# Retimed weight, operand and output-weight prefetch across the seven-product retention projection, with its staging-buffer assignment

A Trainium2 kernel in Tile, reviewed for correctness before it was run.

## The reference

~~~python
import math
import jax, jax.numpy as jnp
from jax import lax
import numpy as np
D_MODEL = 1024
BATCH = 1
SEQ = 1024
DEPTH = 1
GRID_W = 64
CTX_LEN = 256
NA_HEADS = 8
NA_HEAD_DIM = 64
NA_WIN_H = 8
NA_WIN_W = 16
RET_HEADS = 4
RET_QK_DIM = 128
RET_V_DIM = 256
RET_CHUNK = 128
D_FF = int(math.ceil(8 * D_MODEL / 3 / 128)) * 128
CONV_W = 3
ROPE_BASE = 10000.0
EPS = 1e-6
NA_W = NA_HEADS * NA_HEAD_DIM
RET_QK_W = RET_HEADS * RET_QK_DIM
RET_V_W = RET_HEADS * RET_V_DIM
IN_SPLITS = [NA_W, NA_W, NA_W, RET_QK_W, RET_QK_W, RET_V_W, RET_V_W, D_MODEL, D_MODEL]
IN_COLS = sum(IN_SPLITS)
IN_OFFSETS = [int(o) for o in np.cumsum(IN_SPLITS)[:-1]]
kernel_name = "hybrid_natten_retention_convffn_dit"
def _rmsnorm(x, g):
    xf = x.astype(jnp.float32)
    y = xf * lax.rsqrt(jnp.mean(xf * xf, axis=-1, keepdims=True) + EPS)
    return y.astype(x.dtype) * g
def _modulate(h, shift, scale):
    return h * (1.0 + scale) + shift
def _heads(t, n_heads):
    b, n, _ = t.shape
    return t.reshape(b, n, n_heads, -1).transpose(0, 2, 1, 3)
def _merge_heads(t):
    b, h, n, d = t.shape
    return t.transpose(0, 2, 1, 3).reshape(b, n, h * d)
def _rope_axis(t, pos):
    nf = t.shape[-1] // 2
    inv = ROPE_BASE ** (-jnp.arange(nf, dtype=jnp.float32) / nf)
    ang = pos.astype(jnp.float32)[:, None] * inv[None, :]
    cos = jnp.cos(ang).astype(t.dtype)
    sin = jnp.sin(ang).astype(t.dtype)
    t1, t2 = t[..., :nf], t[..., nf:]
    return jnp.concatenate([t1 * cos - t2 * sin, t1 * sin + t2 * cos], axis=-1)
def _rope2d(t, rows, cols):
    half = t.shape[-1] // 2
    return jnp.concatenate([_rope_axis(t[..., :half], rows), _rope_axis(t[..., half:], cols)], axis=-1)
def _na_latent(q, k, v, kc, vc, rpb):
    b, h, n_rows, w, hd = q.shape
    kh = min(NA_WIN_H, n_rows)
    kw = NA_WIN_W
    cols = np.arange(w)
    c_start = np.clip(cols - kw // 2, 0, w - kw)
    cidx = c_start[:, None] + np.arange(kw)[None, :]
    dc = cidx - cols[:, None] + (NA_WIN_W - 1)
    qs = q * (hd ** -0.5)
    def row_block(r):
        r_start = jnp.clip(r - kh // 2, 0, n_rows - kh)
        kb = lax.dynamic_slice_in_dim(k, r_start, kh, axis=2)
        vb = lax.dynamic_slice_in_dim(v, r_start, kh, axis=2)
        k_win = kb[:, :, :, cidx]
        v_win = vb[:, :, :, cidx]
        q_row = lax.dynamic_index_in_dim(qs, r, axis=2, keepdims=False)
        dr = r_start + jnp.arange(kh) - r + (NA_WIN_H - 1)
        bias = rpb[:, dr[None, :, None], dc[:, None, :]]
        s_loc = jnp.einsum('bhqd,bhiqjd->bhqij', q_row, k_win) + bias[None]
        s_loc = s_loc.reshape(b, h, w, kh * kw)
        s_ctx = jnp.einsum('bhqd,bhcd->bhqc', q_row, kc)
        p = jax.nn.softmax(jnp.concatenate([s_loc, s_ctx], axis=-1).astype(jnp.float32), axis=-1).astype(v.dtype)
        p_loc = p[..., :kh * kw].reshape(b, h, w, kh, kw)
        p_ctx = p[..., kh * kw:]
        return (jnp.einsum('bhqij,bhiqjd->bhqd', p_loc, v_win)
                + jnp.einsum('bhqc,bhcd->bhqd', p_ctx, vc))
    out = lax.map(row_block, jnp.arange(n_rows))
    return out.transpose(1, 2, 0, 3, 4)
def _na_context(qc, kc, vc):
    s = jnp.einsum('bhqd,bhkd->bhqk', qc * (qc.shape[-1] ** -0.5), kc)
    p = jax.nn.softmax(s.astype(jnp.float32), axis=-1).astype(vc.dtype)
    return jnp.einsum('bhqk,bhkd->bhqd', p, vc)
def _ret_scan(q, k, v, log_g, s0, strict):
    b, h, n, dk = q.shape
    dv = v.shape[-1]
    L = RET_CHUNK
    nc = n // L
    lg = log_g.astype(jnp.float32)
    pos = jnp.arange(L, dtype=jnp.float32)
    diff = pos[:, None] - pos[None, :]
    keep = (diff > 0) if strict else (diff >= 0)
    dmat = jnp.where(keep[None], jnp.exp(lg[:, None, None] * jnp.maximum(diff, 0.0)[None]), 0.0).astype(q.dtype)
    xi = jnp.exp(lg[:, None] * (pos + 1.0)[None]).astype(q.dtype)[None, :, :, None]
    zeta = jnp.exp(lg[:, None] * (L - 1.0 - pos)[None]).astype(q.dtype)[None, :, :, None]
    g_chunk = jnp.exp(lg * L).astype(q.dtype)[None, :, None, None]
    def to_chunks(t):
        return t.reshape(b, h, nc, L, t.shape[-1]).transpose(2, 0, 1, 3, 4)
    def step(state, qkv):
        qc, kc, vc = qkv
        scores = jnp.einsum('bhld,bhmd->bhlm', qc, kc) * dmat
        out = (jnp.einsum('bhlm,bhmv->bhlv', scores, vc)
               + jnp.einsum('bhld,bhdv->bhlv', qc, state) * xi)
        state = g_chunk * state + jnp.einsum('bhmd,bhmv->bhdv', kc * zeta, vc)
        return state, out
    s_fin, outs = lax.scan(step, s0, (to_chunks(q), to_chunks(k), to_chunks(v)))
    return outs.transpose(1, 2, 0, 3, 4).reshape(b, h, n, dv), s_fin
def _bi_retention(q, k, v, lg_f, lg_b, s_f, s_b):
    o_f, sf = _ret_scan(q, k, v, lg_f, s_f, False)
    o_b, sb = _ret_scan(jnp.flip(q, 2), jnp.flip(k, 2), jnp.flip(v, 2), lg_b, s_b, True)
    return o_f + jnp.flip(o_b, 2), sf, sb
def _ret_output(o, g):
    of = o.astype(jnp.float32)
    mu = jnp.mean(of, axis=-1, keepdims=True)
    var = jnp.mean(jnp.square(of - mu), axis=-1, keepdims=True)
    on = ((of - mu) * lax.rsqrt(var + EPS)).astype(o.dtype)
    return _merge_heads(on) * jax.nn.silu(g)
def _merge(o_na, o_ret, gate_na, gate_ret, w_proj_na, w_proj_ret, w_out):
    merged = jax.nn.sigmoid(gate_na) * (o_na @ w_proj_na) + jax.nn.sigmoid(gate_ret) * (o_ret @ w_proj_ret)
    return merged @ w_out
def _conv_ffn(h, w_up, conv_w, conv_b, w_down):
    u = h @ w_up
    n = u.shape[1]
    pad = CONV_W // 2
    up = jnp.pad(u, ((0, 0), (pad, pad), (0, 0)))
    u = sum(up[:, i:i + n] * conv_w[i] for i in range(CONV_W)) + conv_b
    a, val = jnp.split(u, 2, axis=-1)
    return (jax.nn.silu(a) * val) @ w_down
def setup_inputs(seed: int = 0) -> dict:
    key = jax.random.key(seed)
    ks = jax.random.split(key, 20)
    def nrm(k, shape, s):
        return jax.random.normal(k, shape, jnp.float32) * s
    base_decay = jnp.asarray(np.log(1.0 - 2.0 ** (-5.0 - np.arange(RET_HEADS))), jnp.float32)
    return {
        "x": nrm(ks[0], (BATCH, SEQ, D_MODEL), 1.0),
        "c": nrm(ks[1], (BATCH, D_MODEL), 1.0),
        "ctx": nrm(ks[2], (BATCH, CTX_LEN, D_MODEL), 1.0),
        "c_ctx": nrm(ks[3], (D_MODEL,), 1.0),
        "w_ada": nrm(ks[4], (DEPTH, D_MODEL, 6 * D_MODEL), 0.5 * D_MODEL ** -0.5),
        "b_ada": nrm(ks[5], (DEPTH, 6 * D_MODEL), 0.01),
        "norm1_g": 1.0 + nrm(ks[6], (DEPTH, D_MODEL), 0.01),
        "w_in": nrm(ks[7], (DEPTH, D_MODEL, IN_COLS), D_MODEL ** -0.5),
        "na_rpb": nrm(ks[8], (DEPTH, NA_HEADS, 2 * NA_WIN_H - 1, 2 * NA_WIN_W - 1), 0.1),
        "ret_log_decay_fwd": base_decay[None] * (1.0 + nrm(ks[9], (DEPTH, RET_HEADS), 0.05)),
        "ret_log_decay_bwd": base_decay[None] * (1.0 + nrm(ks[10], (DEPTH, RET_HEADS), 0.05)),
        "w_proj_na": nrm(ks[11], (DEPTH, NA_W, D_MODEL), NA_W ** -0.5),
        "w_proj_ret": nrm(ks[12], (DEPTH, RET_V_W, D_MODEL), RET_V_W ** -0.5),
        "w_out": nrm(ks[13], (DEPTH, D_MODEL, D_MODEL), D_MODEL ** -0.5),
        "norm2_g": 1.0 + nrm(ks[14], (DEPTH, D_MODEL), 0.01),
        "w_up": nrm(ks[15], (DEPTH, D_MODEL, 2 * D_FF), D_MODEL ** -0.5),
        "conv_w": nrm(ks[16], (DEPTH, CONV_W, 2 * D_FF), CONV_W ** -0.5),
        "conv_b": nrm(ks[17], (DEPTH, 2 * D_FF), 0.01),
        "w_down": nrm(ks[18], (DEPTH, D_FF, D_MODEL), D_FF ** -0.5),
        "final_norm_g": 1.0 + nrm(ks[19], (D_MODEL,), 0.01),
    }
def reference(x, c, ctx, c_ctx, w_ada, b_ada, norm1_g, w_in, na_rpb, ret_log_decay_fwd,
              ret_log_decay_bwd, w_proj_na, w_proj_ret, w_out, norm2_g, w_up, conv_w, conv_b,
              w_down, final_norm_g):
    b, n, _ = x.shape
    n_rows = n // GRID_W
    t = jnp.arange(n)
    rows = t // GRID_W
    cols = t % GRID_W
    c_silu = jax.nn.silu(c)[:, None, :]
    cctx_silu = jax.nn.silu(c_ctx)[None, :]
    for l in range(DEPTH):
        last = l == DEPTH - 1
        sh1, sc1, g1, sh2, sc2, g2 = jnp.split(c_silu @ w_ada[l] + b_ada[l], 6, axis=-1)
        csh1, csc1, cg1, csh2, csc2, cg2 = jnp.split(cctx_silu @ w_ada[l] + b_ada[l], 6, axis=-1)
        hx = _modulate(_rmsnorm(x, norm1_g[l]), sh1, sc1)
        hc = _modulate(_rmsnorm(ctx, norm1_g[l]), csh1, csc1)
        (xq, xk, xv, xrq, xrk, xrv, xrg, xga, xgb) = jnp.split(hx @ w_in[l], IN_OFFSETS, axis=-1)
        (cq, ck, cv, crq, crk, crv, crg, cga, cgb) = jnp.split(hc @ w_in[l], IN_OFFSETS, axis=-1)
        kc_na, vc_na = _heads(ck, NA_HEADS), _heads(cv, NA_HEADS)
        grid = lambda tt: _heads(tt, NA_HEADS).reshape(b, NA_HEADS, n_rows, GRID_W, NA_HEAD_DIM)
        o_na = _na_latent(grid(xq), grid(xk), grid(xv), kc_na, vc_na, na_rpb[l])
        o_na = _merge_heads(o_na.reshape(b, NA_HEADS, n, NA_HEAD_DIM))
        rk_scale = RET_QK_DIM ** -0.5
        qc_r, kc_r, vc_r = _heads(crq, RET_HEADS), _heads(crk, RET_HEADS) * rk_scale, _heads(crv, RET_HEADS)
        s_zero = jnp.zeros((b, RET_HEADS, RET_QK_DIM, RET_V_DIM), x.dtype)
        o_ret_c, s_f, s_b = _bi_retention(qc_r, kc_r, vc_r, ret_log_decay_fwd[l], ret_log_decay_bwd[l], s_zero, s_zero)
        q_r = _rope2d(_heads(xrq, RET_HEADS), rows, cols)
        k_r = _rope2d(_heads(xrk, RET_HEADS), rows, cols) * rk_scale
        o_ret_x, _, _ = _bi_retention(q_r, k_r, _heads(xrv, RET_HEADS), ret_log_decay_fwd[l], ret_log_decay_bwd[l], s_f, s_b)
        o_ret = _ret_output(o_ret_x, xrg)
        x = x + g1 * _merge(o_na, o_ret, xga, xgb, w_proj_na[l], w_proj_ret[l], w_out[l])
        hx2 = _modulate(_rmsnorm(x, norm2_g[l]), sh2, sc2)
        x = x + g2 * _conv_ffn(hx2, w_up[l], conv_w[l], conv_b[l], w_down[l])
        if not last:
            o_na_c = _merge_heads(_na_context(_heads(cq, NA_HEADS), kc_na, vc_na))
            o_ret_c = _ret_output(o_ret_c, crg)
            ctx = ctx + cg1 * _merge(o_na_c, o_ret_c, cga, cgb, w_proj_na[l], w_proj_ret[l], w_out[l])
            hc2 = _modulate(_rmsnorm(ctx, norm2_g[l]), csh2, csc2)
            ctx = ctx + cg2 * _conv_ffn(hc2, w_up[l], conv_w[l], conv_b[l], w_down[l])
    return _rmsnorm(x, final_norm_g)
_drawn_inputs = setup_inputs
def setup_inputs(seed=0):
    import zlib
    import numpy as np
    out = dict(_drawn_inputs(seed))
    spreads = {}
    factors = {'b_ada': 5.403,
     'norm1_g': 8.0,
     'na_rpb': 8.0,
     'norm2_g': 8.0,
     'conv_b': 8.0,
     'final_norm_g': 5.673}
    for name, (base, spread) in spreads.items():
        noise = np.random.default_rng([zlib.crc32(name.encode()), seed]).standard_normal(out[name].shape)
        drawn = base * np.exp(spread * noise) if base else spread * noise
        out[name] = __import__('jax').numpy.asarray(drawn.astype(out[name].dtype))
    for name, factor in factors.items():
        out[name] = (out[name] * factor).astype(out[name].dtype)
    return out
~~~

## The kernel before

This version passed the check below.

Parts that the change does not touch are left out, as marked.

~~~python
from contextlib import nullcontext
import concourse.bass as bass
import concourse.tile as tile
from concourse import mybir
from concourse._compat import with_exitstack
from concourse.masks import make_identity
F32 = mybir.dt.float32
F32R = mybir.dt.float32r
AF = mybir.ActivationFunctionType
ALU = mybir.AluOpType
AX = mybir.AxisListType
PSUM = bass.MemoryType.PSUM
DRAM = bass.MemoryType.DRAM
P = 128
D = 1024
KB = D // P
T = 1024
NTB = T // P
C = 256
NCB = C // P
GW = 64
GR = T // GW
NJ = 8
NA_HEADS = 8
HD = 64
NPAIR = NA_HEADS // 2
RH = 4
DV = 256
FF = 2816
NF = FF // P
NPE = KB // 2
EPS = 1e-6
RKS = 128.0 ** -0.5
NEG = -1.0e30
@with_exitstack
def tile_hybrid_layer(ctx, tc: tile.TileContext, io, dbg=None):
    nc = tc.nc
    vec, act, pool, pe, sync = nc.vector, nc.scalar, nc.gpsimd, nc.tensor, nc.sync
    def sb(name, side, bufs=1):
        return tc.alloc_tile_pool(name=name, bufs=bufs, side=side, reuse_waits="tile")
    def ps(name, side, bufs=1):
        return tc.alloc_tile_pool(name=name, bufs=bufs, side=side, space=PSUM, reuse_waits="tile")
    dram = tc.alloc_tile_pool(name="dram", bufs=1, space=DRAM)
    d_ona = dram.tile([NPAIR, P, T], F32, name="d_ona")
    d_on = dram.tile([2, 2, NPAIR, P, 512], F32, name="d_on")
    d_b = dram.tile([KB, 2, P, 512], F32, name="d_b")
    d_r = dram.tile([2, NPAIR, 2, 512], F32, name="d_r")
    d_oret = dram.tile([RH * 2, P, T], F32, name="d_oret")
    d_x1 = dram.tile([T, D], F32, name="d_x1")
    d_ada = dram.tile([32, P], F32, name="d_ada")
    d_s = dram.tile([8, 4, P, 512], F32, name="d_s")
    d_g = dram.tile([RH + KB, 4, P, 512], F32, name="d_g")
    d_gate = dram.tile([2 * KB, 2, P, 512], F32, name="d_gate")
    d_pn = dram.tile([KB, 2, P, 512], F32, name="d_pn")
    d_orr = dram.tile([RH * 2, P, T], F32, name="d_orr")
    d_a = dram.tile([7, NF // 2, P, 512], F32, name="d_a")
    d_h = dram.tile([NTB // 2, P, KB, P], F32, name="d_h")
    d_t = dram.tile([4, NTB // 2, P, KB // 2, P], F32, name="d_t")
    d_w = dram.tile([NF // 2, 4, P, 512], F32, name="d_w")
    d_p = dram.tile([KB // 2, 4, P, 512], F32, name="d_p")
    d_rt = dram.tile([2, KB // 2, P, 512], F32, name="d_rt")
    cpool = sb("const", "left")
    edge = sb("edge", "right")
    tick = cpool.tile([P, 16], F32, name="pad")[:, 0:1]
    ex = cpool.tile([P, 5], F32, name="ex")
    edge.tile([P, 24], F32, name="pad")
    def const(name, shape):
        t = cpool.tile(shape, F32, name=name)
        sync.dma_start(t, io[name])
        return t
    ident = cpool.tile([P, P], F32, name="ident")
    make_identity(nc, ident)
    mhalf = cpool.tile([P, NTB + NCB], F32, name="mhalf")
    pool.memset(mhalf, -0.5)
    col = cpool.tile([P, 48], F32, name="col")
    rcol = cpool.tile([P, NPAIR, 2, NJ], F32, name="rcol")
    wpool = sb("wstream", "left")
    def split(hi, lo, src, lo_eng=None):
        act.copy(hi, src)
        (lo_eng or vec).tensor_tensor(lo, src, hi.bitcast(F32), ALU.subtract)
    def rawload(src, pin=lambda ins: ins):
        raw = wpool.tile([P, 512], F32, tag="raw", bufs=3, name="raw")
        pin(sync.dma_start(raw, src))
        return raw
    def wtile():
        return wpool.tile([P, 2, 512], F32R, tag="wc", bufs=6, name="wc")
# ... lines 87 to 115 left out
    hc = [hcpool.tile([P, KB, C], F32R, name="hc0"), {}]
# ... lines 117 to 120 left out
    def hxs(which, half):
        return lambda k: hxp(which, k, half * 512, 512)
    def hcs(which):
        return lambda k: hcp(which, k, 0, C)
    csp = sb("cs", "right")
    s0 = sb("start", "right")
    p0 = ps("start_ps", "right")
    ssq = cpool.tile([P, NTB + NCB], F32, name="ssq")
    rstd = cpool.tile([P, NTB + NCB], F32, name="rstd")
    xs, xT = {}, {}
    def s_tile(tag, bufs, n=D):
        return s0.tile([P, n], F32, tag=tag, bufs=bufs, name=tag)
# ... lines 133 to 143 left out
    def low(grid, half, kb, dt):
        p, n = (hxpool, 512) if grid else (hcpool, C)
        return p.tile([P, n], dt, tag=f"low{half}{kb}", name="low")
    for kb in (*range(KB // 2, KB), *range(KB // 2)):
        for half in range(2):
            hx[0][kb, half] = hxpool.tile([P, 512], F32R, tag=f"high{half}{kb}", name="hx0")
# ... lines 150 to 152 left out
    def p_tile(tag):
        return p0.tile([P, 512], F32, tag=tag, bufs=2 if tag == "tp" else 3, name=tag)
# ... lines 155 to 160 left out
    def transp(tb, kbs, tags=None, idle=0):
        grid, half, i = tb < NTB, tb // 4 % 2 if tb < NTB else 0, tb % 4 if tb < NTB else tb - NTB
        for n, kb in enumerate(kbs):
            if i == 0 and (grid or kb % 2 == 0):
                tps[grid, half, kb] = p_tile(tags[n])
                if not grid:
# ... lines 167 to 191 left out
    ccin = s0.tile([P, KB, 2], F32, name="ccin")
    ccol = s0.tile([P, KB, 32], F32, name="ccol")
    vec.memset(ccol, 0.0)
    cs2 = csp.tile([P, D], F32, name="cs")
# ... lines 196 to 205 left out
    GROUPS = [[kb] for kb in range(4)] + [[4, 5], [6, 7]]
    QS = [2 * len(kbs) for kbs in GROUPS]
    sel, sel4 = s0.tile([P, 4], F32, name="sel"), s0.tile([P, 2], F32, name="sel4")
# ... lines 209 to 223 left out
    def ag_ev(g, eng):
        arow_s[g] = s0.tile([P, 256], F32, tag="arow", bufs=1, name="arow")
# ... lines 226 to 240 left out
    acol = cpool.tile([P, 2, KB, 2], F32, name="acol")
# ... lines 242 to 264 left out
    def mm_tile():
        return pmm.tile([P, 512], F32, tag="mm", bufs=2, name="mm")
# ... lines 267 to 273 left out
    def gate_fill(p, tag, bufs, g, wg):
        db, br = g
        for half in range(2):
            m = mm_tile()
            yield from chain(m, wg, hxs(0, half), hxs(1, half), STEP)
            t = p.tile([P, 512], F32, tag=tag, bufs=bufs, name="gs")
# ... lines 280 to 284 left out
    STEP = 3
    NA_FILL = 5
    RET_FILL = 3
    NK = T + C
# ... lines 289 to 295 left out
    def place_lows():
        for i in range(2):
            kls.append([na.tile([P, NK], F32R, name=f"kL{i}{h}") for h in range(2)])
# ... lines 299 to 301 left out
    class Pair:
        def __init__(self, pr):
            self.pr = pr
            self.qS = [na.tile([P, T], F32R, tag=f"qS{h}", bufs=2, name=f"qS{h}") for h in range(2)]
            self.kH = [na.tile([P, NK], F32R, tag=f"kH{h}", bufs=2, name=f"kH{h}") for h in range(2)]
            self.kL = kls[pr % 2]
            self.vT = na.tile([P, NK], F32, tag="vT", bufs=1, name="vT")
# ... lines 309 to 347 left out
        def values(self):
            self.V = na.tile([P, NJ + NCB, 2, 2, HD], F32R, tag="V", bufs=1, name="V")
            for g0, n in ((0, 4), (4, 4), (8, 2)):
                tp = pna.tile([P, 4, 2, HD], F32, tag="pt", bufs=2, name="vtp")
# ... lines 352 to 356 left out
        def load_bias(self):
            self.bias = []
            for h in range(2):
                t = na.tile([P, 896], F32, tag="bias", bufs=2, name="bias")
                sync.dma_start(t, io["na_bias"][self.pr * 2 + h])
                self.bias.append(t)
    class Unit:
# ... lines 364 to 370 left out
        def scores(self):
            j, nl, nt, k0, pair = self.j, self.nl, self.nt, self.g0 * P, self.pair
            boff = 0 if j == 0 else (640 if j == NJ - 1 else 256)
            sl = [pna.tile([P, 512], F32, tag="sl", bufs=2, name="sl") for _ in range(2)]
            sc = pna.tile([P, 2, 512], F32, tag="sc", bufs=1, name="sc")[:, :, :C]
            self.st = st = na.tile([P, 16], F32, tag="st", bufs=3, name="st")
            self.Pm = Pm = [na.tile([P, 640], F32, tag="P", bufs=2, name="P") for _ in range(2)]
# ... lines 378 to 394 left out
        def transp(self, part):
            if part == 0:
                self.PT = [na.tile([P, 5, 2, P], F32R, tag="PT", bufs=2, name="PT") for _ in range(2)]
                for h in range(2):
                    tp = pna.tile([P, 4, P], F32, tag="pt", bufs=2, name="ptp")
                    for c in range(4):
                        pe.transpose(tp[:, c], self.Pm[h][:, c * P : (c + 1) * P], ident)
                    PT = self.PT[h]
                    act.copy(PT[:, 0:4, 0], tp)
                    vec.tensor_tensor(PT[:, 0:4, 1], tp, PT[:, 0:4, 0].bitcast(F32), ALU.subtract)
            elif self.nch == 5:
                tp = pna.tile([P, 4, P], F32, tag="pt", bufs=2, name="ptp")
                for h in range(2):
                    pe.transpose(tp[:, h], self.Pm[h][:, 4 * P : 5 * P], ident)
                for h in range(2):
                    PT = self.PT[h]
                    act.copy(PT[:, 4, 0], tp[:, h])
                    vec.tensor_tensor(PT[:, 4, 1], tp[:, h], PT[:, 4, 0].bitcast(F32), ALU.subtract)
        def values(self):
            R = pna.tile([P, 2, 2 * P], F32, tag="pt", bufs=2, name="R")
# ... lines 415 to 418 left out
            self.rs = rs = na.tile([P, 2, P], F32, tag="rs", bufs=2, name="rs")
# ... lines 420 to 429 left out
    def ada_load():
        w = na.tile([P, D], F32, tag="aw", bufs=2, name="aw")
# ... lines 432 to 440 left out
    KH = KB // 2
    NH, EARLY, PRE = NF // 2, 4, 4
# ... lines 443 to 475 left out
    dec = cpool.tile([P, RH, 6], F32, name="dec")
# ... lines 477 to 513 left out
    def ctx_mm(t):
        m = mt[0, t, 2] = pna.tile([P, 512], F32, tag="pt", bufs=2, name="cm")
        mm_a(m[:, :C], first[t], hcs(0), hcs(1))
    ch = {}
    with tc.manual_schedule():
# ... lines 519 to 826 left out
        ):
            na.tile(shape, dt, tag=tag, bufs=bufs, name=tag)
        place = na.tile([P, NJ + NCB, 2, 2, HD], F32R, tag="V", bufs=1, name="place").rearrange("p g h i d -> p (g h i d)")
# ... lines 830 to 915 left out
    na.tile([P, 2, P], F32, tag="rs", bufs=2, name="rs")
# ... lines 917 to 952 left out
    rt_ps = pna.tile([P, 512], F32, tag="pt", bufs=2, name="rtp")
    pe.transpose(rt_ps[: 2 * NPAIR * NJ, :P], rcol.rearrange("p a h j -> p (a h j)"), ident)
    rrow = na.tile([P, 2, P], F32, tag="rs", bufs=2, name="rrow")
# ... lines 956 to 963 left out
    cosT = rc.tile([P, NTB + 1, 2, 32], F32, name="rope")
    sync.dma_start(cosT, io["rope"])
    Dm = rc.tile([P, RH, P], F32, name="Dm")
    def decay_masks():
        dtab = rt.tile([P, 4, P], F32, tag="nrm", bufs=2, name="dtab")
        sync.dma_start(dtab, io["dtab"])
        for h in range(RH):
            f, b = lg[:, 0, h : h + 1], lg[:, 1, h : h + 1]
            e1 = rt.tile([P, 2, P], F32, tag="A0", bufs=1, name="e1")[:, 0]
# ... lines 973 to 977 left out
    class Head:
        def __init__(self, h):
# ... lines 980 to 987 left out
            for kb in (4, 5, 0, 1, 6, 7, 2, 3) if h > 1 else self.kbs:
                t = rt.tile([P, 2, 512], F32R, tag="wx", bufs=6, name="wx") if kb >= (KH if h else 6) else None
                self.wr[kb] = wload(io["w_ret"][h, kb], into=t)
            self.init = [rt.tile([P, DV], F32, tag=f"init{i}", bufs=2, name=f"init{i}") for i in range(2)]
# ... lines 992 to 997 left out
        def front(self, i):
# ... lines 999 to 1008 left out
            self.v[i] = v = rt.tile([P, 2, DV], F32R, tag=f"v{vtag}", bufs=1, name="v")
            act.copy(v[:, 0], m[:, 256:512])
            vec.tensor_tensor(v[:, 1], m[:, 256:512], v[:, 0].bitcast(F32), ALU.subtract)
            r0 = rt.tile([P, 2, 2, 2, 32], F32, tag="r0", bufs=2, name="r0")
# ... lines 1013 to 1016 left out
            r1 = rt.tile([P, 2, 2, 2, 32], F32, tag="r1", bufs=2, name="r1")
# ... lines 1018 to 1025 left out
        def turn(self, i):
# ... lines 1027 to 1029 left out
            tp = prt.tile([P, 2, P], F32, tag="s", bufs=2, name="tp")
            for q in range(2):
                pe.transpose(tp[:, q], self.r0[i][:, q], ident)
            self.qk[tb] = qkt = rt.tile([P, 2, 2, P], F32R, tag=f"qk{tb}", bufs=1, name="qk")
            act.copy(qkt[:, 0], tp)
            vec.tensor_tensor(qkt[:, 1], tp, qkt[:, 0].bitcast(F32), ALU.subtract)
        def state(self, i):
            k, v = self.r0[i][:, 1], self.v[i]
            kz = rt.tile([P, 2, 2, P], F32R, tag="kz", bufs=2, name="kz")
            dS = prt.tile([P, 2, DV], F32, tag="w", bufs=2, name="dS")
            need = {NCB: (self.ci,), NCB + NTB - 1: (self.oi,)}.get(i, (0, 1))
            for d in need:
                act.activation(kz[:, d, 0], k, AF.Copy, scale=self.dec(d))
# ... lines 1043 to 1056 left out
            if n + 1 < NTB:
                nx = self.order[n + 1]
                s = rt.tile([P, DV], F32, tag=f"st{nx}", bufs=1, name="st")
                vec.scalar_tensor_tensor(s, self.sts[tb], self.dec(4 + self.ci), dS[:, self.ci], ALU.mult, ALU.add)
                self.sts[nx] = s
            if n > 0:
                d = rt.tile([P, DV], F32, tag=f"ds{tb}", bufs=1, name="ds")
                act.copy(d, dS[:, self.oi])
                self.dss[tb] = d
        def mix_a(self, n):
# ... lines 1067 to 1069 left out
            SS = rt.tile([P, 2, 2, DV], F32R, tag="SS", bufs=1, name="SS")
# ... lines 1071 to 1073 left out
            if n + 1 < NTB:
                self.run = rt.tile([P, DV], F32, tag="run", bufs=2, name="run")
                vec.scalar_tensor_tensor(self.run, run, self.dec(4 + self.oi), self.dss[tb], ALU.mult, ALU.add)
            Ap = prt.tile([P, 2, P], F32, tag="s", bufs=2, name="Ap")
            pe.matmul(Ap, k[:, 0], q, start=True, stop=False, skip_group_check=True)
            pe.matmul(Ap[:, 0], k[:, 1], q[:, 0], start=False, stop=True, skip_group_check=True)
            A0 = rt.tile([P, 2, P], F32, tag="A0", bufs=1, name="A0")
            self.A[n] = A = rt.tile([P, 2, P], F32R, tag="Ahl", bufs=2, name="A")
# ... lines 1082 to 1084 left out
            Q = prt.tile([P, 2, DV], F32, tag="w", bufs=2, name="Q")
            SSf = SS.rearrange("p l i v -> p l (i v)")
            mm3(Q.rearrange("p i v -> p (i v)"), q[:, 0], q[:, 1], SSf[:, 0], SSf[:, 1], True, True)
            self.o[n] = o = rt.tile([P, DV], F32, tag="o", bufs=3, name="o")
            act.activation(o, Q[:, 0], AF.Copy, scale=self.dec(2))
            vec.scalar_tensor_tensor(o, Q[:, 1], self.dec(3), o, ALU.mult, ALU.add)
        def mix_b(self, n):
            A, v, o = self.A[n], self.v[self.order.index(self.back[n]) + NCB], self.o[n]
            O = prt.tile([P, DV], F32, tag="O", bufs=2, name="O")
            mm3(O, A[:, 0], A[:, 1], v[:, 0], v[:, 1], True, True)
            vec.tensor_tensor(o, O, o, ALU.add)
            bs = rt.tile([P, 6], F32, tag="bs", bufs=2, name="bs")
            mvr = rt.tile([P, 4], F32, tag="mvr", bufs=2, name="mvr")
# ... lines 1098 to 1102 left out
        def mix_c(self, n):
            tb, o = self.back[n], self.o[n]
            tp = prt.tile([P, 2, P], F32, tag="s", bufs=2, name="tpo")
# ... lines 1106 to 1108 left out
            ot = rt.tile([P, 2, P], F32, tag="ot", bufs=2, name="ot")
# ... lines 1110 to 1125 left out
    def shares():
        for half in range(2):
            for pr in range(NPAIR):
                o, r = (rt.tile([P, 512], F32, tag="nrm", bufs=2, name=n) for n in ("osum", "rrep"))
                part = lambda t: t.rearrange("p (j x) -> p j x", j=NJ)
                late(sync.dma_start(part(o), local(d_ona[pr], half)))
                for h in range(2):
# ... lines 1133 to 1135 left out
                hi, lo = (t.rearrange("p (r j c) -> p r j c", j=NJ, c=8) for t in (r.bitcast(F32R), rt.tile([P, 512], F32R, tag="kz", bufs=2, name="olo")))
# ... lines 1137 to 1167 left out
    for h in range(RH):
        head = Head(h)
        for i in range(NCB + NTB):
# ... lines 1171 to 1174 left out
            if h == 0 and i == NCB:
                decay_masks()
            if (h == 1 and i >= 1) or h == 2 or (h == 3 and i < 5):
                next(share, None)
    def tail():
# ... lines 1180 to 1182 left out
    STEP = 2
# ... lines 1184 to 1206 left out
    KH = KB // 2
    def g_ps(name):
        return pg.tile([P, 512], F32, tag="g", bufs=6, name=name)
    def g_raw(name):
        return rr.tile([P, 512], F32, tag="r", bufs=10, name=name)
    hxT = {c: [tg.tile([P, KH, 512], F32R, name=f"hx{c}{i}") for i in range(2)] for c in ("T2", "T1", "T3", "T4")}
    ona = [[p_.tile([P, NPAIR, 512], F32R, name=f"ona{half}{i}") for i in range(2)] for half, p_ in enumerate((onp, onap))]
# ... lines 1214 to 1288 left out
    HALVES = {"B11": (0, 0), "B21": (KH, 0), "B22": (KH, 1)}
# ... lines 1290 to 1292 left out
    class Gates(Seven):
# ... lines 1294 to 1307 left out
        def tmp(self):
            return gr.tile([P, 512], F32, tag="p", bufs=6, name="pu")
# ... lines 1310 to 1316 left out
        def dst(self, b, half):
            self.c[b, half] = gr.tile([P, 512], F32, tag="c", bufs=5, name="c")
# ... lines 1319 to 1321 left out
        def fetch(self, b, half):
            if self.kind == "ret" or b == 0:
                self.o = gr.tile([P, 512], F32, tag="o", bufs=2, name="o")
# ... lines 1325 to 1336 left out
        def rows(self, b, half, t):
            i, k = self.n // 2, 2 * (self.n % 2) + b
            rows[i, half, k] = r = row_tile("low", k) if half and not i else t
            vec.tensor_tensor(r, t, self.o, ALU.mult)
            if i or not half:
                pool.dma_start(d_orr[KH * i + k, :, half * 512 : half * 512 + 512], r)
            both = (i, 1 - half, k) in rows
# ... lines 1344 to 1351 left out
            if i and both:
                t4 = gr.tile([P, 512], F32, tag="c", bufs=5, name="t4")
                vec.tensor_tensor(t4, rows[1, 0, k], rows["T1", k], ALU.subtract)
                pool.dma_start(d_rt[1, k], t4)
    def row_tile(which, k):
        return hxpool.tile([P, 512], F32, tag=f"{which}1{k}", bufs=1, name="row")
# ... lines 1358 to 1360 left out
    a2 = cpool.tile([P, KB], F32, name="a2")
    def second_cols():
        pool.tensor_tensor(col[:, 16:48], col[:, 16:48], bcol[:, 16:48], ALU.add)
        pool.tensor_scalar(a2, col[:, 32:40], 1.0, None, ALU.add)
        pool.tensor_tensor(a2, a2, gcol[:, 1], ALU.mult)
        tpa = g_ps("tpa")
        pe.transpose(tpa[:32, :P], col[:, 16:48], ident)
        arow = ap_.tile([32, P], F32, name="arow")
        act.copy(arow, tpa[:32, :P])
        sync.dma_start(d_ada, arow)
    hs = [hx_sums(k) for k in range(KH)]
    order = [(db, half) for d0 in (KH, 0) for half in range(2) for db in range(d0, d0 + 4)]
    sgt, stores = {}, []
    def sg_load(n):
        db, half = order[n]
        if (db, 0) in spilled:
            sgt[n] = onap.tile([P, 512], F32, tag="pn", bufs=5, name="sgt")
            late(sync.dma_start(sgt[n], d_gate[2 * db, half]))
    for n, (db, half) in enumerate(order):
        if n in (5, 6):
            k = len(wpn) - KH
            raw, wc = rawload(io["w_pna"][k, 0], late), wtile()
            late(act.copy(wc[:, 0], raw))
            late(vec.tensor_tensor(wc[:, 1], raw, wc[:, 0].bitcast(F32), ALU.subtract))
            wpn[k] = [wc]
        for k, at in enumerate(((0, 1, 2), (0, 3, 4), (3, 7, 8), (5, 9, 10))):
            for _ in range(at.count(n)):
                next(hs[k])
        if n + 2 < len(order):
            sg_load(n + 2)
        m = g_ps("pn")
        mm_a(m, wpn[db], lambda k: ona[half][0][:, k], lambda k: ona[half][1][:, k])
        if n in sgt:
            t = sgt[n]
            late(act.activation(t, t, AF.Sigmoid))
            late(vec.tensor_tensor(t, m, t, ALU.mult))
        else:
            t = onap.tile([P, 512], F32, tag="pn", bufs=5, name="pnt")
            late(act.copy(t, m))
        if n == 8:
            second_cols()
        if stores:
            late(sync.dma_start(*stores.pop()))
        stores.append((d_pn[db, half], t))
    late(sync.dma_start(*stores.pop()))
    gu[0].load()
    ap_.release()
    onap.release()
    gr = sb("gates", "right")
    PRET = (("A11", "B11"), ("S2", "T2"), ("A12", "B21"), ("S3", "T3"), ("A22", "T4"), ("S1", "T1"), ("S4", "B22"))
    xraw, xop, wraw, wop_ = {}, {}, {}, {}
    def x_load(p, k, tile):
        c = PRET[p][1]
        if c == "T2":
            xraw[p, k] = rows["T1", k]
        elif c == "T3":
            xraw[p, k] = rows[0, 1, k]
        else:
            xraw[p, k] = t = tile()
            i, half = HALVES.get(c, (0, 0))
            sync.dma_start(t, d_rt[int(c[1] == "4"), k] if c[0] == "T" else d_orr[i + k, :, half * 512 : half * 512 + 512])
    def x_split(p, k):
        r, i = ((0, 0), (0, KH), (1, KH))[(0, 1, 2, 0, 1, 2, 1)[p]]
        xop[p, k] = [hxpool.tile([P, 512], F32R, tag=f"{t}{r}{i + k}", bufs=1, name="xop") for t in ("high", "low")]
        split(*xop[p, k], xraw.pop((p, k)))
    def w_load(p, n):
        a = PRET[p][0]
        if a[0] == "A":
            src = io["w_pret"][n + KH * (int(a[1]) - 1), int(a[2]) - 1]
        else:
            src = d_p[n, {"1": 0, "2": 1, "3": 2, "4": 3}[a[1]]]
        if p == 0 or n % 2:
            wraw[p, n] = rawload(src)
        else:
            wraw[p, n] = gtile(1, F32, "wr")
            sync.dma_start(wraw[p, n], src)
    def w_split(p, n):
        wop_[p, n] = wc = wtile()
        split(wc[:, 0], wc[:, 1], wraw.pop((p, n)))
    steps = interleaved(0, len(gu))
    last = len(gu) - 1
    marks = {steps.index((last, k)): k for k in range(7)}
    for n, (i, k) in enumerate(steps):
        gu[i].step(k)
        if k in (1, 2, 3):
            puts(pret_sums if n < 40 else up_sums, (gu[i].u3 if k == 3 else gu[i].u2)[:, 0:1], 2)
        if n in marks:
            m = marks[n]
            if m < 4:
                x_load(0, m, lambda: g_raw("xr"))
            if 0 < m < 5:
                x_split(0, m - 1)
            if m in (4, 5):
                w_load(0, m - 4)
            if m > 4:
                w_split(0, m - 5)
            if m == 6:
                for c in range(KH):
                    x_load(1, c, None)
                    x_split(1, c)
    gr.release()
    tg.release()
    rr.release()
    onp.release()
    gpool = [sb(f"gates{i}", "right") for i in range(2)]
    def gtile(half, dt, name):
        return gpool[half].tile([P, 512], dt, tag="g", bufs=2 * KB + 1, name=name)
    sg = {}
    wop = sb("wout", "right")
    gate1 = wop.tile([P, D], F32, name="gate1")
    def brow(i, t):
        sync.dma_start(t, d_ada[8 * i : 8 * i + 8].rearrange("a b -> (a b)").unsqueeze(0).to_broadcast([P, D]))
        return t
    def merge_load(db, half):
        sg[db, half] = t = [gtile(half, F32, "sg") for _ in range(2)]
        sync.dma_start(t[0], d_pn[db, half])
        sync.dma_start(t[1], d_gate[2 * db + 1, half])
    def merge_gate(db, half):
        t = sg[db, half][1]
        if (db, 1) in spilled:
            act.activation(t, t, AF.Sigmoid)
    def merged(db, half, src):
        s_, g = sg[db, half]
        vec.tensor_tensor(g, src, g, ALU.mult)
        pool.tensor_tensor(g, g, s_, ALU.add)
    mg = {}
    def merge(db, half):
        g = sg[db, half][1]
        mg[db, half] = h_, l_ = gtile(half, F32R, "mh"), gtile(half, F32R, "ml")
        split(h_, l_, g)
    wo, woraw = {}, {}
    def wo_load(kb, dh=0):
        woraw[kb, dh] = raw = gtile(1, F32, "wr") if dh == 0 else wpool.tile([P, 512], F32, tag="raw", bufs=3, name="raw")
        sync.dma_start(raw, io["w_out"][dh, kb])
    def wo_split(kb, dh=0):
        if dh == 0:
            wo[kb, dh] = t = wop.tile([P, 2, 512], F32R, tag="wo", bufs=KB, name="wo")
        else:
            wo[kb, dh] = t = wop.tile([P, 2, 512], F32R, tag="wx", bufs=2, name="wx") if kb >= 6 else wtile()
        split(t[:, 0], t[:, 1], woraw.pop((kb, dh)))
    def p_bank(g, n):
        return g_ps("pr") if g == 0 or n > 1 else mm_tile()
    pb, p1, u2, u3 = {}, {}, {}, {}
    GROUP = (0, 1, 0, 1, 1, 0, 0)
    AHEAD = {0: 2, 1: 3, 2: 4, 3: 5, 5: 6}
    WO = {1: (0, 1), 2: (2, 3), 3: (4, 5), 4: (6,), 5: (7,)}
    WX = {24: (6,), 25: (7,), 26: (0, 1), 27: (2, 3)}
    NQ = 7 * KH
    def loads(q):
        p, n = divmod(q, KH)
        if p in AHEAD:
            x_load(AHEAD[p], n, lambda: gtile(1, F32, "xr"))
        if q + 2 < NQ:
            w_load(*divmod(q + 2, KH))
        for kb in WO.get(q, ()):
            wo_load(kb)
        for kb in WX.get(q, ()):
            wo_load(kb, 1)
    def product(q):
        p, n = divmod(q, KH)
        if p < 2:
            pb[p, n] = p_bank(p, n)
        bank, w = pb[GROUP[p], n], wop_[p, n]
        for k in range(KH):
            open3(bank, w[:, 0, k * P : (k + 1) * P], w[:, 1, k * P : (k + 1) * P], *xop[p, k], p in (0, 1, 5) and k == 0, p in (2, 4, 6) and k == KH - 1)
    def evacuated(q):
        p, n = divmod(q, KH)
        bank = pb[GROUP[p], n]
        if p == 0:
            p1[n] = row_tile("high", n)
            act.copy(p1[n], bank)
        elif p == 1:
            u2[n] = gtile(1, F32, "u2")
            vec.tensor_tensor(u2[n], p1[n], bank, ALU.subtract)
        elif p == 2:
            merged(n, 0, bank)
        elif p == 3:
            u3[n] = row_tile("low", n)
            vec.tensor_tensor(u3[n], bank, p1[n], ALU.subtract)
        elif p == 4:
            vec.tensor_tensor(p1[n], bank, p1[n], ALU.subtract)
            merged(n + KH, 0, p1[n])
        elif p == 5:
            vec.tensor_tensor(u3[n], u3[n], bank, ALU.subtract)
            merged(n + KH, 1, u3[n])
        else:
            vec.tensor_tensor(u2[n], u2[n], bank, ALU.add)
            merged(n, 1, u2[n])
    with tc.manual_schedule():
        for q in (0, 1):
            loads(q)
        for q in range(NQ + 1):
            p, n = divmod(q, KH)
            if q + 2 < NQ:
                loads(q + 2)
            for q0, b, half in ((5, 0, 0), (13, KH, 0), (17, KH, 1), (22, 0, 1)):
                if 0 <= q - q0 < KH:
                    merge_load(b + q - q0, half)
            if q == 10:
                brow(0, gate1)
            if q < NQ:
                product(q)
            if q:
                evacuated(q - 1)
            if q + 2 < NQ:
                w_split(*divmod(q + 2, KH))
            if p in AHEAD:
                x_split(AHEAD[p], n)
            for kb in WO.get(q, ()):
                wo_split(kb)
            for kb in WX.get(q, ()):
                wo_split(kb, 1)
            for q0, half in ((8, 0), (24, 1)):
                if 0 <= q - q0 < KH:
                    merge_gate(q - q0, half)
            for q0, b in ((10, 0), (18, KH)):
                if 0 <= q - q0 < KH:
                    merge(b + q - q0, 0)
    hxpool.release()
    pg.release()
    pmm.release()
    h2p = sb("h2", "left")
    h2 = [[h2p.tile([P, 2, 512], F32R, tag="h2", bufs=KB, name="h2a") for _ in range(KB)], None]
    op = sb("outp", "right")
    po = ps("out_ps", "left")
    pu = [ps("u_ps0", "right")]
    def out_proj(tb):
        half, ts = tb // 4, slice((tb % 4) * P, (tb % 4 + 1) * P)
        x1 = op.tile([P, D], F32, tag="x1", bufs=3, name="x1")
        xr = op.tile([P, D], F32, tag="xn", bufs=2, name="xn")
        sync.dma_start(x1, io["x"][tb * P : (tb + 1) * P])
        for dh in range(2):
            cs = slice(dh * 512, dh * 512 + 512)
            m = po.tile([P, 512], F32, tag="o", bufs=2, name="om")
            for kb in range(KB):
                wc = wo[kb, dh]
                h_, l_ = mg[kb, half]
                mm3(m, h_[:, ts], l_[:, ts], wc[:, 0], wc[:, 1], kb == 0, kb == KB - 1)
            vec.tensor_tensor(xr[:, cs], m, gate1[:, cs], ALU.mult)
            vec.tensor_tensor(x1[:, cs], xr[:, cs], x1[:, cs], ALU.add)
        sync.dma_start(d_x1[tb * P : (tb + 1) * P], x1)
        ss = op.tile([P, 2], F32, tag="ss", bufs=2, name="ss")
        act.activation(xr, x1, AF.Square, accum_out=ss[:, 0:1])
        vec.tensor_scalar(ss[:, 0:1], ss[:, 0:1], 1.0 / D, EPS, ALU.mult, ALU.add)
        pool.tensor_tensor(ss[:, 1:2], ss[:, 0:1], mhalf[:, 0:1], ALU.pow)
        vec.tensor_scalar(xr, x1, ss[:, 1:2], None, ALU.mult)
        return xr
    vos = {}
    def norm_out(tb, xr):
        half, ts = tb // 4, slice((tb % 4) * P, (tb % 4 + 1) * P)
        if tb == 4:
            h2[1] = {kb: (gtile(0, F32R, "h2h"), gtile(0, F32R, "h2l")) for kb in range(KH, KB)}
            for b in range(4):
                vos[b] = [gtile(0, F32, "vo").rearrange("p (k t) -> p k t", t=P) for _ in range(2)]
                for i, t in enumerate(vos[b]):
                    sync.dma_start(t, d_h[b, :, i * KH : (i + 1) * KH])
        vr = op.tile([P, KB, P], F32, tag="v", bufs=2, name="v")
        for kg in range(2):
            tp = po.tile([P, 4, P], F32, tag="t", bufs=2, name="tp2")
            for k in range(4):
                pe.transpose(tp[:, k], xr[:, (kg * 4 + k) * P : (kg * 4 + k + 1) * P], ident)
            for k in range(4):
                kb = kg * 4 + k
                a, sh = a2[:, kb : kb + 1], col[:, 24 + kb : 25 + kb]
                v = vr[:, kb]
                if half and kb < KH:
                    act.activation(v, tp[:, k], AF.Identity, bias=sh, scale=a)
                    continue
                vec.tensor_scalar(v, tp[:, k], a, sh, ALU.mult, ALU.add)
                t = h2[half][kb]
                h_, l_ = (t[:, 0, ts], t[:, 1, ts]) if half == 0 else (t[0][:, ts], t[1][:, ts])
                act.activation(h_, tp[:, k], AF.Identity, bias=sh, scale=a)
                vec.tensor_tensor(l_, v, h_.bitcast(F32), ALU.subtract)
        if half == 0:
            sync.dma_start(d_h[tb], vr)
            return
        (b11, b21), (b12, b22) = vos[tb - 4], (vr[:, :KH], vr[:, KH:])
        vec.tensor_tensor(b11, b11, b12, ALU.subtract)
# ... lines 1639 to 1647 left out
    def u_bank(n):
        return pu[n % 2].tile([P, 512], F32, tag="u", bufs=4, name="u")
    class Opening:
# ... lines 1651 to 1658 left out
        def split(self, k, into=None):
            w = wtile() if into is None else None
            self.w[k] = w = (w[:, 0], w[:, 1]) if into is None else [gtile(0, F32R, into) for _ in range(2)]
            split(*w, self.raw[k])
        def prod(self, k):
            c = ("B11", "B21", "B22")[k]
            if k == 0:
                self.X, self.p1 = u_bank(0 if self.n < 3 else 1), gtile(0, F32, "pu")
            elif k == 2:
                self.Z = u_bank(self.n)
# ... lines 1669 to 1673 left out
        def keep_z(self):
            self.z = rp.tile([P, 512], F32, tag="r", bufs=12, name="zs")
            act.copy(self.z, self.Z)
        def keep(self, u=None):
            self.u = u
            self.c = u[:, 0:512] if u is not None else rp.tile([P, 512], F32, tag="r", bufs=12, name="cs")
            act.copy(self.c, self.X)
    A11, A12, A22, S1, S2, S3, S4 = range(7)
    class Stream:
        def __init__(self, srcs, ahead):
            self.srcs, self.ahead, self.tiles, self.n = srcs, ahead, {}, 0
        def get(self, src):
            n = self.n
            assert self.srcs[n] == src
# ... lines 1688 to 1692 left out
    def conv(j, gate, value):
        at = tap.tile([P, T], F32, tag="act", bufs=3, name="at")
        ta = tap.tile([P, T], F32, tag="ta", bufs=1, name="ta")
# ... lines 1696 to 1717 left out
    class Up(Seven):
# ... lines 1719 to 1727 left out
        def raw(self, src):
            return ur_load(src) if src is not None else rp.tile([P, 512], F32, tag="r", bufs=12, name="s")
        def tmp(self):
            return gtile(0, F32, "pu")
        def banks(self):
            self.X, self.Y, self.Z = (u_bank(self.n) for _ in range(3))
# ... lines 1734 to 1746 left out
    class Later(Up):
# ... lines 1748 to 1752 left out
        def step(self, m):
# ... lines 1754 to 1765 left out
            if n == 3:
                self.u = [self.o.u or uu_tile(), uu_tile()]
                if self.o.u is None:
                    act.copy(self.dst(0, 0), self.o.c)
# ... lines 1770 to 1776 left out
    DOWN = (("A11", "B11"), ("S2", "T2"), ("A12", "B21"), ("S3", "T3"), ("S1", "T1"), ("A22", "T4"), ("S4", "B22"))
# ... lines 1778 to 1784 left out
    with tc.manual_schedule():
        for kb in (4, 5):
            wo[kb, 1] = wload(io["w_out"][1, kb], into=op.tile([P, 2, 512], F32R, tag="wx", bufs=2, name="wx"))
        nx = out_proj(0)
    opening = [Opening(n) for n in range(EARLY)]
    o0, o1, o2, o3 = opening
    xr = None
    for tb in range(NTB):
        if tb == NTB - 1:
# ... lines 1794 to 1805 left out
        if tb:
            norm_out(tb - 1, xr)
        xr = nx
    for _ in up_sums:
        pass
    with tc.manual_schedule():
# ... lines 1812 to 1814 left out
        o1.keep_p()
        ts, vr = slice(3 * P, 4 * P), [gtile(0, F32, "vr").rearrange("p (k t) -> p k t", t=P) for _ in range(2)]
        tps7 = [po.tile([P, 4, P], F32, tag="t", bufs=2, name="tp2") for _ in range(2)]
        o0.prod(1)
        for kg in (1, 0):
            for k in range(4):
                pe.transpose(tps7[kg][:, k], xr[:, (4 * kg + k) * P : (4 * kg + k + 1) * P], ident)
        o1.prod(1)
        op.release()
# ... lines 1824 to 1828 left out
        def ur_load(src):
            t = rp.tile([P, 512], F32, tag="r", bufs=12, name="ur")
            sync.dma_start(t, src)
            return t
        def uu_tile():
            return tap.tile([P, T], F32, tag="uu", bufs=4, name="uu")
        combs = {c: [tpl.tile([P, 4, KH, P], F32R, name=f"T{c}{i}") for i in range(2)] for c in (1, 0, 2, 3)}
# ... lines 1836 to 1852 left out
        (b11, b21), (b12, b22) = vos[3], vr
        t2, t3 = (gtile(0, F32, "vt").rearrange("p (k t) -> p k t", t=P) for _ in range(2))
        for kb in (*range(KH, KB), *range(KH)):
            v, tp, a, sh = vr[kb // KH][:, kb % KH], tps7[kb // 4][:, kb % 4], a2[:, kb : kb + 1], col[:, 24 + kb : 25 + kb]
# ... lines 1857 to 1908 left out
    cw = tap.tile([P, 2 * NF, 3], F32, name="cw")
    sync.dma_start(cw, io["conv_w"])
    cb = tap.tile([P, 2 * NF], F32, name="cb")
# ... lines 1912 to 1919 left out
    for _, i, n in sorted(order):
        if i or n > 1:
            units[i].step(n)
        if n in (1, 3) and i >= EARLY - 1:
# ... lines 1924 to 1934 left out
    fg = dp.tile([P, D], F32, name="fg")
    sync.dma_start(fg, io["final_g"].to_broadcast([P, D]))
    gate2 = brow(3, dp.tile([P, D], F32, name="gate2"))
    ssf = dp.tile([P, NTB, 6], F32, name="ssf")
    QB = NTB // 2
    NL = 4
    def dw_tile(tag, bufs):
        return dp.tile([P, 512], F32, tag=tag, bufs=bufs, name=tag)
    def operands(p, j):
        a, w = h2p.tile([P, 2, 512], F32R, tag="h2", bufs=KB, name="ahl"), wtile()
        for t, c in zip((a, w), DOWN[p]):
            src = stream.get((j, c))
            if c == "A12":
                act.activation(t[:, 0], src, AF.Copy, scale=-1.0)
# ... lines 1949 to 1952 left out
    def rows_of(tb, dh):
        t = dw_tile("xr", 4)
        sync.dma_start(t, d_x1[tb * P : (tb + 1) * P, dh * 512 : dh * 512 + 512])
        return t
    def gs(dh):
        return slice(dh * 512, dh * 512 + 512)
    banks = [[pd[g].tile([P, 512], F32, tag="y", bufs=4, name="y") for _ in range(QB)] for g in range(2)]
# ... lines 1960 to 1987 left out
    stream = Stream([(j, c) for p in DOWN for j in range(NH) for c in p], 8)
    p1, u2, u3 = ([gtile(0, F32, "pd") for _ in range(QB)] for _ in range(3))
    steps(0, range(NH), True, False)
    for b in range(QB):
# ... lines 1992 to 2030 left out
    with tc.manual_schedule():
        tl = [operands(6, j) for j in range(NH - NL, NH)]
        for b in range(QB):
            ts = slice(b * P, (b + 1) * P)
            z, junk = dw_tile("z", 6), dw_tile("xr", 4)
            part[b, 1] = z
            last = b == QB - 1
# ... lines 2038 to 2070 left out
def layout(inputs):
# ... lines 2072 to 2074 left out
    out = {"x": ac(g["x"][0]), "ctx": ac(g["ctx"][0])}
    cols = lambda v: v.reshape(-1, P).T
    out["cvec"] = ac(np.stack([g["c"][0], g["c_ctx"]]))
    w_ada, b_ada = g["w_ada"][0], g["b_ada"][0]
# ... lines 2079 to 2091 left out
    o_k, o_v, o_rq, o_rk, o_rv, o_rg, o_ga, o_gb = 512, 1024, 1536, 2048, 2560, 3584, 4608, 5632
    blk = lambda off: w_in[:, off : off + P]
    out["w_qkv"] = ac(np.stack([np.stack([stat(blk(o + p * P)) for o in (0, o_k, o_v)]) for p in range(NPAIR)]))
    out["w_ret"] = ac(
# ... lines 2096 to 2144 left out
def build(nc, arrays):
    io = {k: nc.dram_tensor(f"in_{k}", a.shape, mybir.dt.from_np(a.dtype), kind="ExternalInput").ap() for k, a in arrays.items()}
    io["out"] = nc.dram_tensor("out_0_dram", (T, D), F32, kind="ExternalOutput").ap()
# ... lines 2148 to 2158 left out
~~~

## The change

The change lengthens the prefetch distance of the retention projection's 28-step loop. Raw weights are requested three steps before the iteration that splits them, and operand loads and splits are spread by an explicit table `XS`. The `w_out` splits go one per step over steps 2 to 9, and the second-half `w_out` loads get their own table `WX_LOAD`. Weight blocks are re-dealt between the three `raw` slots and the 17-slot `gtile(1)` pool, and two `merge_load` windows move one step later so that the pool still fits.

~~~diff
--- before.py
+++ after.py
@@ -1428,9 +1428,9 @@
         if a[0] == "A":
             src = io["w_pret"][n + KH * (int(a[1]) - 1), int(a[2]) - 1]
         else:
             src = d_p[n, {"1": 0, "2": 1, "3": 2, "4": 3}[a[1]]]
-        if p == 0 or n % 2:
+        if n % 2 == 0 or (p, n) == (0, 1):
             wraw[p, n] = rawload(src)
         else:
             wraw[p, n] = gtile(1, F32, "wr")
             sync.dma_start(wraw[p, n], src)
@@ -1449,10 +1449,10 @@
             if m < 4:
                 x_load(0, m, lambda: g_raw("xr"))
             if 0 < m < 5:
                 x_split(0, m - 1)
-            if m in (4, 5):
-                w_load(0, m - 4)
+            for n_ in {4: (0, 1), 5: (2,)}.get(m, ()):
+                w_load(0, n_)
             if m > 4:
                 w_split(0, m - 5)
             if m == 6:
                 for c in range(KH):
@@ -1501,22 +1501,20 @@
     def p_bank(g, n):
         return g_ps("pr") if g == 0 or n > 1 else mm_tile()
     pb, p1, u2, u3 = {}, {}, {}, {}
     GROUP = (0, 1, 0, 1, 1, 0, 0)
-    AHEAD = {0: 2, 1: 3, 2: 4, 3: 5, 5: 6}
-    WO = {1: (0, 1), 2: (2, 3), 3: (4, 5), 4: (6,), 5: (7,)}
+    XS = {q0 + k: (p, k) for p, q0 in ((2, 2), (3, 6), (4, 10), (5, 14), (6, 20)) for k in range(KH)}
+    WO = {2 + kb: kb for kb in range(KB)}
     WX = {24: (6,), 25: (7,), 26: (0, 1), 27: (2, 3)}
+    WX_LOAD = {22: (6,), 23: (7,), 24: (0, 1), 25: (2,), 26: (3,)}
     NQ = 7 * KH
     def loads(q):
-        p, n = divmod(q, KH)
-        if p in AHEAD:
-            x_load(AHEAD[p], n, lambda: gtile(1, F32, "xr"))
-        if q + 2 < NQ:
+        if q in XS:
+            x_load(*XS[q], lambda: gtile(1, F32, "xr"))
+        if 3 <= q + 2 < NQ:
             w_load(*divmod(q + 2, KH))
-        for kb in WO.get(q, ()):
-            wo_load(kb)
-        for kb in WX.get(q, ()):
-            wo_load(kb, 1)
+        if q in WO:
+            wo_load(WO[q])
     def product(q):
         p, n = divmod(q, KH)
         if p < 2:
             pb[p, n] = p_bank(p, n)
@@ -1546,29 +1544,29 @@
         else:
             vec.tensor_tensor(u2[n], u2[n], bank, ALU.add)
             merged(n, 1, u2[n])
     with tc.manual_schedule():
-        for q in (0, 1):
+        for q in (1, 2):
             loads(q)
         for q in range(NQ + 1):
-            p, n = divmod(q, KH)
-            if q + 2 < NQ:
-                loads(q + 2)
-            for q0, b, half in ((5, 0, 0), (13, KH, 0), (17, KH, 1), (22, 0, 1)):
+            for q0, b, half in ((5, 0, 0), (13, KH, 0), (18, KH, 1), (23, 0, 1)):
                 if 0 <= q - q0 < KH:
                     merge_load(b + q - q0, half)
+            loads(q + 3)
+            for kb in WX_LOAD.get(q, ()):
+                wo_load(kb, 1)
             if q == 10:
                 brow(0, gate1)
             if q < NQ:
                 product(q)
             if q:
                 evacuated(q - 1)
             if q + 2 < NQ:
                 w_split(*divmod(q + 2, KH))
-            if p in AHEAD:
-                x_split(AHEAD[p], n)
-            for kb in WO.get(q, ()):
-                wo_split(kb)
+            if q in XS:
+                x_split(*XS[q])
+            if q in WO:
+                wo_split(WO[q])
             for kb in WX.get(q, ()):
                 wo_split(kb, 1)
             for q0, half in ((8, 0), (24, 1)):
                 if 0 <= q - q0 < KH:
~~~

## The check

The check is the build for the chip, then a run in the instruction-level simulator with its race detector on. The run must end, and the outputs must be finite and agree with the reference within bounds. The ways it can end:

A. it passes
B. a data race: two accesses to the same memory (SBUF, PSUM or DRAM) that nothing orders, a PSUM bank conflict among them
C. a semaphore race: a wait that different increments can meet, or an increment or clear that is not ordered with a wait and can change what the wait sees
D. deadlock or hang: instructions wait on each other for ever, whether the build finds the cycle, the simulator stops, or the run times out
E. NaN or inf turns up in an output or on the way
F. wrong values: finite, but they differ from the reference by more than the check allows
G. a read of memory that was never written or still holds another tile's data, or an access out of bounds
H. the build refuses the kernel: no space, an operand or instruction that the hardware rules do not allow, or a check of the builder such as low-precision accumulation
I. the chip stops the program with an error

## The review, before the run

The arithmetic is untouched. What moves is the time of loads and splits and the staging slot each load uses. The risks are a missing or doubled load, a slot cycle inside `manual_schedule`, and an operand tile replaced before its last product.

**Weight coverage.** `w_load(0, 0..2)` now runs at marks 4 and 5. All three satisfy `n % 2 == 0 or (p, n) == (0, 1)`, so none reaches `gtile` before `gpool` exists. `loads(1)`, `loads(2)` and then `loads(q + 3)` with `3 <= q + 2 < NQ` fetch steps 3 to 27 once each. Splits 0 and 1 run at marks 5 and 6, and `w_split(q + 2)` covers 2 to 27. Each `pop` finds its key.

**Operands.** `XS` has 20 distinct keys. Products 2 to 6 finish splitting at steps 5, 9, 13, 17 and 23, and are first used at 8, 12, 16, 20 and 24.

The `bufs=1` tags are safe. Product 3 replaces product 0 (last used at step 3) from step 6. Product 4 replaces 1 (step 7) from step 10. Product 5 replaces 2 (step 11) from step 14. Product 6 replaces 4 (step 19) from step 20.

`rows[0, 1, k]` now lives until steps 6 to 9. `u3[n]` takes the same `low1{n}` tag only at iterations 13 to 16.

**`gtile(1)`, 17 slots.** Live tiles in code order:
- Through step 17 the peak is 10: for example `u2` ×4, `x40`, `x41`, `w11`, `w13`, `wo7` and one more awaiting its split at step 8.
- Step 17 ends with 6: `w21`, `x60` and `u2` ×4.
- Step 18 reaches 10.
- Step 19 reaches 13 and ends at 12.
- Step 20 reaches 16 and ends at 15.
- Step 21 adds `merge_load(7, 1)` and reaches exactly 17. Then `merged(4, 1)`, `w_split` of 23 and `x_split(6, 1)` bring it to 14.
- Steps 22 to 26 stay at or below 15.

No allocation needs a release that comes later in the code. This includes the `u2` tiles that the vector engine writes first.

**`raw`, 3 slots; least trusted.** Steady state holds two even-numbered weights. Step 22 holds `w24`, `w26` and `wx6`. Step 23 holds `w26`, `wx6` and `wx7`.

At step 24 two more loads are written ahead of the releases they need: `w_split` of 26 and `wo_split(6, 1)`, both later in step 24. Those splits read data loaded at steps 21 and 22. Before them the engines need only `sg[7, 1]` (step 21), weights split at step 22 and operands split by step 23. Nothing there sits behind the blocked sync DMA.

At step 25 `wx2` waits for `wo_split(7, 1)`; at step 26 `wx3` waits for `wo_split(0, 1)`. `merge_load` now precedes these loads, so `merge_gate(2, 1)` and `merge_gate(3, 1)` have their data queued first. The previous version already asked for four raw tiles at step 23 and five at step 24, and it built. No cycle.

**Second-half weights.** Blocks 6, 7, 0, 1, 2, 3 load at steps 22, 23, 24, 24, 25, 26 and split at 24, 25, 26, 26, 27, 27. First-half `wo` loads and splits cover 0 to 7 once. At most five of the six `wc` slots are live at step 27.

**Gate order.** Half-1 loads run at 18 to 21 for blocks 4 to 7, merged at 21 to 24. Blocks 0 to 3 load at 23 to 26, take their sigmoid at 24 to 27 and merge at 25 to 28. Half 0 is unchanged.

**Before the loop.** Mark 5 can hold three raw slots. That region is not under manual order, so `w_split(0, 0)` can free one.

**PSUM and engines.** Banks, `start`/`stop` flags and evacuation are unchanged. `pool` reads only SBUF tiles in `merged`, as the PSUM page of the Trainium skill requires of GpSimd.

**DRAM.** `d_p`, `d_rt` and `d_orr` are tracked tiles whose writers precede all these reads in the code. DMA order on a queue is not relied on.

**Names.** `AHEAD` and the loop-local `p, n` have no remaining use in the visible code.

Chances: A 92%, B 1%, C 0.5%, D 3.5%, E 0.5%, F 1%, G 0.5%, H 0.8%, I 0.2%.

Forecast: A.

## The result

The version passed the check. It also gave the right result on a Trainium2 chip.

## An earlier try

An earlier version of this change deadlocked:

~~~text
DeadlockException: Deadlock detected!
Tile raw_10993 (needed by I-10994, InstDMACopy from kernel.py::1494) is waiting for a slot of tag 'raw' (without tag= or offset=, a tile's tag is its name) of pool 'wstream' (bufs=3); all of that tag's slots are held by raw_10961, raw_10963, raw_10991.
If the tiles on a line above must be live at the same time, raise bufs= for their tag or give some of them another tag.
  line 2152, in kernel: build(nc, arrays)
  line 2145, in build: with tile.TileContext(nc) as tc:
~~~

From that version to this one:

~~~diff
--- before.py
+++ after.py
@@ -1499,28 +1499,27 @@
             wo[kb, dh] = t = wop.tile([P, 2, 512], F32R, tag="wx", bufs=2, name="wx") if kb >= 6 else wtile()
         split(t[:, 0], t[:, 1], woraw.pop((kb, dh)))
     def p_bank(g, n):
         return g_ps("pr") if g == 0 or n > 1 else mm_tile()
     pb, p1, u2, u3 = {}, {}, {}, {}
     GROUP = (0, 1, 0, 1, 1, 0, 0)
     XS = {q0 + k: (p, k) for p, q0 in ((2, 2), (3, 6), (4, 10), (5, 14), (6, 20)) for k in range(KH)}
     WO = {2 + kb: kb for kb in range(KB)}
     WX = {24: (6,), 25: (7,), 26: (0, 1), 27: (2, 3)}
+    WX_LOAD = {22: (6,), 23: (7,), 24: (0, 1), 25: (2,), 26: (3,)}
     NQ = 7 * KH
     def loads(q):
         if q in XS:
             x_load(*XS[q], lambda: gtile(1, F32, "xr"))
         if 3 <= q + 2 < NQ:
             w_load(*divmod(q + 2, KH))
         if q in WO:
             wo_load(WO[q])
-        for kb in WX.get(q, ()):
-            wo_load(kb, 1)
     def product(q):
         p, n = divmod(q, KH)
         if p < 2:
             pb[p, n] = p_bank(p, n)
         bank, w = pb[GROUP[p], n], wop_[p, n]
         for k in range(KH):
             open3(bank, w[:, 0, k * P : (k + 1) * P], w[:, 1, k * P : (k + 1) * P], *xop[p, k], p in (0, 1, 5) and k == 0, p in (2, 4, 6) and k == KH - 1)
     def evacuated(q):
         p, n = divmod(q, KH)
@@ -1543,22 +1542,24 @@
             vec.tensor_tensor(u3[n], u3[n], bank, ALU.subtract)
             merged(n + KH, 1, u3[n])
         else:
             vec.tensor_tensor(u2[n], u2[n], bank, ALU.add)
             merged(n, 1, u2[n])
     with tc.manual_schedule():
         for q in (1, 2):
             loads(q)
         for q in range(NQ + 1):
-            loads(q + 3)
             for q0, b, half in ((5, 0, 0), (13, KH, 0), (18, KH, 1), (23, 0, 1)):
                 if 0 <= q - q0 < KH:
                     merge_load(b + q - q0, half)
+            loads(q + 3)
+            for kb in WX_LOAD.get(q, ()):
+                wo_load(kb, 1)
             if q == 10:
                 brow(0, gate1)
             if q < NQ:
                 product(q)
             if q:
                 evacuated(q - 1)
             if q + 2 < NQ:
                 w_split(*divmod(q + 2, KH))
             if q in XS:
~~~

## Which parts matter

Each of these was run through the same check:

- the change without its part at lines 1432 to 1432 (from `if p == 0 or n % 2:`) of the kernel before: passed the check

## Why

The change keeps every product and evacuation and moves loads and splits. It needs each load to get a slot without waiting for something queued behind it. `manual_schedule` is read here as keeping each engine's work in code order.

**`raw`, three slots.** The earlier try shows how this breaks. It loaded second-half `w_out` blocks inside `loads(q + 3)`, ahead of that step's `merge_load`. Step 23 loaded blocks 0 and 1. Step 24 loaded blocks 2 and 3, then called `merge_load(1, 1)`.

The tile numbers fit. The holders `raw_10961` and `raw_10963` are a consecutive pair, then come `raw_10991` and the waiter `raw_10993`. After block 1's DMA, step 23 creates:
- 4 for `merge_load(0, 1)`,
- 12 matmuls, if `open3` (not shown) emits three,
- 3 for `evacuated(22)`,
- 3 for the weight split,
- 4 for `x_split(6, 3)`.

These 26 fill 10965 to 10990. The waiter is therefore the load of block 3, and the holders are blocks 0, 1 and 2.

In code order the waiter is in step 24 and the holders' loads precede it. The first split that frees one, `wo_split(0, 1)`, is in step 26. Ahead of that split, `evacuated(25)` runs `merged(1, 1)` on the vector engine. That needs `merge_load(1, 1)`, queued on `sync` behind the waiter. If `(1, 1)` is in `spilled` (not shown), `merge_gate(1, 1)` in step 25 closes the same ring on `act`.

The passing version changes two things:
- `merge_load` comes before `loads(q + 3)`.
- `WX_LOAD: {22: (6,), 23: (7,), 24: (0, 1), 25: (2,), 26: (3,)}` delays the loads.

Blocks 0 and 1 wait in step 24 for `w_split` of weight 26 and `wo_split(6, 1)`. Before those, the engines need `sg[7, 1]`, requested at step 21. Block 2 waits for `wo_split(7, 1)` in step 25. Block 3 waits for `wo_split(0, 1)` in step 26, and `merge_load(1, 1)` was queued before any load of step 24. By reading, either change alone opens this ring; no run separates them.

**`gtile(1)`, 17 slots.** Step 18 ends at 10 tiles and step 19 at 12. Step 20 reaches 16 and ends at 15. Step 21 adds two for `merge_load(7, 1)` and reaches 17, then falls to 14. With the old start at step 17, step 20 would ask for 18. By reading, `sync` would then wait for `x_split(6, 0)` later in that step: a stall (not run).

**Which pool takes which weight.** With the condition at line 1432 left as `p == 0 or n % 2`, the version passed. The new dealing is not needed to pass. Its clause `(p, n) == (0, 1)` does matter given the rest: without it, mark 4 would call `gtile` before it is defined and tracing would stop (not run).

**Operand tiles.** Products 4 and 6 share tags. `XS` starts product 6's splits at step 20, after product 4's last use at step 19. An `x_split(6, 0)` written in step 16 would make `act` wait for the product of step 19, whose weight is split behind it at step 17: a ring (not run).

**Coverage.** Weights 0 to 2 load at marks 4 and 5, 3 and 4 through `loads(1)` and `loads(2)`, and 5 to 27 in steps 0 to 22. Each is split once.

The evidence does not settle how near the other waits are to a ring, nor what the left-out gate code holds in `raw` before the loop.

## On a chip

Little is left open for correctness: the result states that the version also gave the right result on a Trainium2 chip. Whether the longer prefetch distance saves time there is not settled, since no timing is shown.

## The review in hindsight

The forecast was right, and the place it trusted least, `raw`, is where the earlier try deadlocked. The step that came nearest to that ring was the order on the `sync` queue: "`merge_load` now precedes these loads, so `merge_gate(2, 1)` and `merge_gate(3, 1)` have their data queued first." It also named, for each blocked load, the split that frees its slot and, for the two loads of step 24, what must run before that split. Its `gtile(1)` count, 17 at step 21, stands up to a recount.

One argument is weak: "The previous version already asked for four raw tiles at step 23 and five at step 24, and it built." The counts are correct, but they do not carry over. A count does not show which loads stand behind the one that waits. The earlier try, counted the same way, asked for five at step 23 and seven at step 24, and it deadlocked because `merge_load(1, 1)` stood behind the load of block 3. What decides is the queue order, which the review had traced as well. It named gates 2 and 3 but not block 1, whose gate load closed the ring in the earlier try.

## What to carry to other kernels

When loads are moved earlier under a fixed per-engine order, list for each load that must wait for a slot which later step frees it, and then everything that step's engines need first. If any of that data is queued on the same DMA queue behind the waiting load, the build deadlocks. Counting tiles against slots does not settle it: the kernel before and the passing version both asked for five tiles on three slots and built. Queue loads that are needed sooner ahead of prefetches that may block.
